# A change to a kernel

A Trainium2 kernel in raw Bass. Each change is traced through the code before it is run; then its result is given, and at the end why.

## The inputs

From the reference program:

~~~python
D_MODEL = 1024
BATCH = 1
SEQ = 2048
DEPTH = 1
CHUNK = 64
D_MIX = D_MODEL
DN_HEADS = 4
DN_HEAD_DIM = 128
DN_WIDTH = DN_HEADS * DN_HEAD_DIM
SHORT_CONV = 4
CONF_WIDTH = D_MIX - DN_WIDTH
CONF_KERNEL = 31
C_IN = 4 * DN_WIDTH + 2 * DN_HEADS + 2 * CONF_WIDTH
N_GROUPS = 4
EXPERTS_PER_GROUP = 8
N_EXPERTS = N_GROUPS * EXPERTS_PER_GROUP
TOP_K = 2
D_EXPERT = 512
MOE_BLOCK = 128
EPS = 1e-6
kernel_name = 'hybrid_deltanet_conformer_hiermoe'
_drawn_inputs = setup_inputs
def setup_inputs(seed: int = 0) -> dict:
    key = jax.random.key(seed)
    ks = jax.random.split(key, 21)
    f32 = jnp.float32
    def nrm(k, shape, scale):
        return jax.random.normal(k, shape, f32) * scale
    def gain(k, shape):
        return 1.0 + 0.01 * jax.random.normal(k, shape, f32)
    x = nrm(ks[0], (BATCH, SEQ, D_MODEL), 1.0)
    norm_mix = gain(ks[1], (DEPTH, D_MODEL))
    w_in = nrm(ks[2], (DEPTH, D_MODEL, C_IN), D_MODEL ** -0.5)
    conv_qkv = nrm(ks[3], (DEPTH, SHORT_CONV, 3 * DN_WIDTH), SHORT_CONV ** -0.5)
    a_log = jnp.log(jax.random.uniform(ks[4], (DEPTH, DN_HEADS), f32, 1.0, 16.0))
    dt = jnp.exp(jax.random.uniform(ks[5], (DEPTH, DN_HEADS), f32, math.log(1e-3), math.log(1e-1)))
    dt_bias = dt + jnp.log(-jnp.expm1(-dt))
    o_norm = gain(ks[6], (DEPTH, DN_HEAD_DIM))
    w_dw = nrm(ks[7], (DEPTH, CONF_KERNEL, CONF_WIDTH), CONF_KERNEL ** -0.5)
    b_dw = nrm(ks[8], (DEPTH, CONF_WIDTH), 0.01)
    ln_g = gain(ks[9], (DEPTH, CONF_WIDTH))
    ln_b = nrm(ks[10], (DEPTH, CONF_WIDTH), 0.01)
    w_out = nrm(ks[11], (DEPTH, D_MIX, D_MODEL), D_MIX ** -0.5)
    norm_ffn = gain(ks[12], (DEPTH, D_MODEL))
    w_rg = nrm(ks[13], (DEPTH, D_MODEL, N_GROUPS), D_MODEL ** -0.5)
    b_rg = nrm(ks[14], (DEPTH, N_GROUPS), 0.01)
    w_re = nrm(ks[15], (DEPTH, D_MODEL, N_EXPERTS), D_MODEL ** -0.5)
    b_re = nrm(ks[16], (DEPTH, N_EXPERTS), 0.01)
    w_gate = nrm(ks[17], (DEPTH, N_EXPERTS, D_MODEL, D_EXPERT), D_MODEL ** -0.5)
    w_up = nrm(ks[18], (DEPTH, N_EXPERTS, D_MODEL, D_EXPERT), D_MODEL ** -0.5)
    w_down = nrm(ks[19], (DEPTH, N_EXPERTS, D_EXPERT, D_MODEL), D_EXPERT ** -0.5)
    norm_final = gain(ks[20], (D_MODEL,))
    return {'x': x, 'norm_mix': norm_mix, 'w_in': w_in, 'conv_qkv': conv_qkv, 'a_log': a_log,
            'dt_bias': dt_bias, 'o_norm': o_norm, 'w_dw': w_dw, 'b_dw': b_dw, 'ln_g': ln_g,
            'ln_b': ln_b, 'w_out': w_out, 'norm_ffn': norm_ffn, 'w_rg': w_rg, 'b_rg': b_rg,
            'w_re': w_re, 'b_re': b_re, 'w_gate': w_gate, 'w_up': w_up, 'w_down': w_down,
            'norm_final': norm_final}
def setup_inputs(seed=0):
    import zlib
    import numpy as np
    out = dict(_drawn_inputs(seed))
    spreads = {}
    factors = {'norm_mix': 2.817,
     'o_norm': 4.316,
     'b_dw': 3.367,
     'ln_g': 4.798,
     'ln_b': 5.158,
     'norm_ffn': 3.16,
     'b_rg': 3.976,
     'b_re': 3.71,
     'norm_final': 5.895}
    for name, (base, spread) in spreads.items():
        noise = np.random.default_rng([zlib.crc32(name.encode()), seed]).standard_normal(out[name].shape)
        drawn = base * np.exp(spread * noise) if base else spread * noise
        out[name] = __import__('jax').numpy.asarray(drawn.astype(out[name].dtype))
    for name, factor in factors.items():
        out[name] = (out[name] * factor).astype(out[name].dtype)
    return out
~~~

## The kernel

This version passes the check below. Parts that the changes do not touch are left out, as marked.

~~~python
from contextlib import ExitStack
import concourse.bass as bass
from concourse import mybir
F32 = mybir.dt.float32
I32 = mybir.dt.int32
U32 = mybir.dt.uint32
ACT = mybir.ActivationFunctionType
ALU = mybir.AluOpType
AX = mybir.AxisListType
P = 128
D = 1024
SEQ = 2048
KD = D // P
H = 4
DN = H * P
CF = D - DN
DN_COLS = 4 * DN + 2 * H
SHORT = 4
G_TOK = 256
NG = SEQ // G_TOK
NT = SEQ // P
LEVELS = 7
EPS = 1e-6
EXP_LN = "natural_log_exp_and_others"
# ... lines 25 to 27 left out
N_GROUPS = 4
EXP_PER_GROUP = 8
N_EXP = N_GROUPS * EXP_PER_GROUP
N_LOGIT = N_GROUPS + N_EXP
C_ID, C_TRI, C_STRICT, C_ONES, C_LVL = 0, 1, 2, 3, 4
N_CONST = 4 + LEVELS
class Signal:
    def __init__(self, sem, per=1, lead=1):
        self.sem, self.per, self.lead = sem, per, lead
    def after(self, eng, rnd, k=None):
        k = self.per if k is None else k
        eng.wait_ge(self.sem, rnd * self.per + k + self.lead)
def bcast(ap, n):
    return ap.unsqueeze(len(ap.shape)).to_broadcast([*ap.shape, n])
def mid(ap, n):
    return ap.unsqueeze(1).to_broadcast([ap.shape[0], n, ap.shape[1]])
def deltanet_pass(nc, ctx, env):
    x, w_in, y_dnT = env["x"], env["w_in"], env["y_dnT"]
    consts, banks = env["consts"], env["banks"]
    own = ctx.enter_context(ExitStack())
    def sb(name, shape, dt=F32):
        return own.enter_context(nc.sbuf_tensor(name, shape, dt))
# ... lines 50 to 63 stand in the diff
    xr = sb("x_rstd", [P, 2])
    hT = sb("hT", [P, KD, G_TOK])
    U = sb("u_raw", [P, 12, G_TOK + SHORT - 1])
    QKV = [sb(f"qkv{i}", [P, 12, G_TOK]) for i in range(2)]
    ZS = [sb(f"silu_z{i}", [P, 2, DN]) for i in range(2)]
# ... lines 69 to 112 left out
    sem = env["sem"]
    PIECES = [(4 * DN, DN_COLS)] + [(n * DN, (n + 1) * DN) for n in range(4)]
    weights_in = [sem(f"p1_weights_in{n}") for n in range(len(PIECES))]
    params_in = sem("p1_params_in")
    x_in = Signal(sem("p1_x_in"), 16)
    y_out = Signal(sem("p1_y_out"), 16)
    once = sem("p1_once")
    bank_full = sem("p1_bank_full")
    bank_taken = sem("p1_bank_taken")
    x_sq = Signal(sem("p1_x_squared"), 2)
    x_ln = Signal(sem("p1_x_ln"))
    x_rs = Signal(sem("p1_x_rstd"))
    x_nrm = Signal(sem("p1_x_normed"), 2)
# ... lines 126 to 131 left out
    z_exp = Signal(sem("p1_z_exp"))
    z_silu = Signal(sem("p1_z_silu"), 3)
# ... lines 134 to 182 left out
    def units(g):
# ... lines 184 to 192 left out
        if g < NG - 1:
            order += ["z0", "z1"]
        return {name: n for n, name in enumerate(order)}
    U_ITER = len(units(1))
    U_FIRST = len(units(-1)) + len(units(0))
    ONCE = 1 + 2 + LEVELS - 2
# ... lines 199 to 205 stand in the diff
                self.bp = (like * U_ITER + U_FIRST - U_ITER) % 2
            else:
                self.base = self.bp = 0 if like < 0 else len(units(-1))
        def bank(self, name):
# ... lines 210 to 215 left out
        def full(self, eng, name):
            eng.wait_ge(bank_full, self.base + self.u[name] + 1 + 1)
        def taken(self, eng, name):
            eng.wait_ge(bank_taken, self.base + self.u[name] + 1 + 1)
    last = Iter(NG - 1, NG - 1)
    last.base, last.bp, last.u = last.base + len(last.u), (last.bp + len(last.u)) % 2, {"y1": 0}
# ... lines 222 to 229 left out
    def tok(g, j=0, n=G_TOK):
        return bass.ds(g * G_TOK + j * P, n)
    def sp(eng):
        eng.dma_start(nm_bc[:, :], env["norm_mix"].partition_broadcast(P)).then_inc(params_in, 16)
        eng.dma_start(convw[:, :, :], env["conv_qkvT"]).then_inc(params_in, 16)
        eng.dma_start(onorm[:, :], env["o_norm"].rearrange("(p a) -> p a", a=1)).then_inc(params_in, 16)
# ... lines 236 to 242 stand in the diff
        def body(it):
# ... lines 244 to 249 stand in the diff
        def store_y(g):
            eng.dma_start(y_dnT[:, tok(g)].rearrange("(h p) t -> p h t", p=P), yT[:, :, :]).then_inc(y_out.sem, 16)
        over_groups(eng, body)
        last.taken(eng, "y1")
        store_y(NG - 1)
    def pe(eng):
        def transposes(it):
            for n in range(4):
                j, half = n // 2, n % 2
                it.open_bank(eng, f"h{n}")
                if half == 0:
                    x_nrm.after(eng, it.g + 1, j + 1)
                for q in range(4):
                    k = half * 4 + q
                    ins = eng.transpose(it.bank(f"h{n}")[:, q * P:(q + 1) * P], xt[:, j, k * P:(k + 1) * P], ident)
                ins.then_inc(bank_full, 1)
        def quarters(it):
# ... lines 267 to 271 left out
            dst = it.bank("ba")
# ... lines 273 to 276 left out
            ins.then_inc(bank_full, 1)
            yield
            for b in range(6):
# ... lines 280 to 282 left out
                dst = it.bank(f"c{b}")
                for q in range(4):
# ... lines 285 to 289 left out
                    if q == 3:
                        ins.then_inc(bank_full, 1)
                    yield
            for j in range(2):
# ... lines 294 to 296 left out
                dst = it.bank(f"z{j}")
                for q in range(4):
# ... lines 299 to 301 left out
                    if q == 3:
                        ins.then_inc(bank_full, 1)
                    yield
        def y_transpose(it, g, j):
# ... lines 306 to 309 left out
            ins.then_inc(bank_full, 1)
# ... lines 311 to 401 left out
        def body(it):
            quarter = quarters(it) if it.fill else iter(())
            fill = lambda: next(quarter, None)
# ... lines 405 to 416 left out
    def act(eng):
        def norm(group):
            eng.wait_ge(x_in.sem, group * 16 + 16 + 1)
# ... lines 420 to 428 left out
        def take_h(it):
            for n in range(4):
                j, half = n // 2, n % 2
# ... lines 432 to 434 left out
        def take(it, name):
            if not it.fill:
                return
            it.full(eng, name)
            src, nxt = it.bank(name), 1 - it.p
            if name == "ba":
                eng.activation(ba[:, :, :], src[:, 0:16].rearrange("p (j c) -> p j c", j=2), ACT.Copy).then_inc(bank_taken, 1)
            elif name[0] == "c":
                b = int(name[1])
                if b == 0:
                    hist.after(eng, it.g)
                eng.activation(U[:, 2 * b:2 * b + 2, SHORT - 1:], src[:, :].rearrange("p (c t) -> p c t", c=2),
                               ACT.Copy).then_inc(bank_taken, 1)
            else:
                j = int(name[1])
                if it.chain and j == 0:
                    y_rows.after(eng, it.g * 2 - 1)
                eng.activation(ZS[nxt][:, j, :], src[:, :], ACT.Copy).then_inc(bank_taken, 1)
# ... lines 453 to 468 left out
        def tile(it, j):
# ... lines 470 to 484 left out
            if j == 0:
# ... lines 486 to 490 left out
                eng.activation(ez[:, :, :], ZS[it.p][:, :, :], ACT.Exp, scale=-1.0).then_inc(z_exp.sem, 1)
# ... lines 492 to 514 left out
            eng.activation(osq[:, :, :], o[:, :, :], ACT.Square).then_inc(o_sq.sem, 1)
# ... lines 516 to 548 left out
        eng.wait_ge(params_in, 16 * 5)
# ... lines 550 to 552 left out
    def dve(eng):
        def normed(group, tiles=(0, 1)):
            x_rs.after(eng, group)
            for j in tiles:
                eng.scalar_tensor_tensor(out=xt[:, j, :], in0=xt[:, j, :], scalar=xr[:, j:j + 1], in1=nm_bc[:, :],
                                         op0=ALU.mult, op1=ALU.mult).then_inc(x_nrm.sem, 1)
        def convolve(it, b, half):
            if not it.fill:
                return
            n = it.g + 1
            dst = QKV[1 - it.p]
            if half == 0:
                it.taken(eng, f"c{b}")
                if b == 0 and it.chain:
                    ks_full.after(eng, it.g * 2 - 1)
            for tap in (2 * half, 2 * half + 1):
                for c in (2 * b, 2 * b + 1):
                    src = U[:, c, tap:tap + G_TOK]
                    w = convw[:, tap, c:c + 1]
                    if tap == 0:
                        eng.tensor_scalar(dst[:, c, :], src, w, None, ALU.mult).then_inc(conv.sem, 1)
                    else:
                        conv.after(eng, n, b * 8 + 2 * (tap - 1) + c % 2 + 1)
                        eng.scalar_tensor_tensor(out=dst[:, c, :], in0=src, scalar=w, in1=dst[:, c, :],
                                                 op0=ALU.mult, op1=ALU.add).then_inc(conv.sem, 1)
            if b == 5 and half == 1:
                eng.tensor_copy(U[:, :, 0:SHORT - 1], U[:, :, G_TOK:]).then_inc(hist.sem, 1)
        def gates_in(it):
            n = it.g + 1
            it.taken(eng, "ba")
            eng.tensor_tensor(ga[:, 0], ba[:, :, H:2 * H], mid(dtb[:, :], 2), ALU.add).then_inc(gate_a.sem, 1)
# ... lines 584 to 586 left out
        def gates_out(it):
# ... lines 588 to 590 left out
            eng.tensor_scalar(ge[:, 0], ge[:, 0], 1.0, None, ALU.add).then_inc(gate_g.sem, 1)
            eng.tensor_tensor(ga[:, 2], ga[:, 2], ge[:, 2], ALU.add).then_inc(gate_g.sem, 1)
            gate_g.after(eng, n, 2)
            eng.reciprocal(beta[p][:, :, :], ge[:, 0]).then_inc(gate_g.sem, 1)
            eng.tensor_tensor(gt[p][:, :, :], ga[:, 2], mid(nega[:, :], 2), ALU.mult).then_inc(gate_g.sem, 1)
        def tile(it, j):
# ... lines 597 to 628 left out
            eng.tensor_tensor(T_[:, :, :], mid(ident, H), Aoff[0][:, :, :], ALU.subtract).then_inc(inv.sem, 1)
            a0T_full.after(eng, T)
            eng.tensor_tensor(M[:, :, :], mid(ident, H), B0, ALU.subtract).then_inc(inv.sem, 1)
            if j == 1:
                convolve(it, 3, 0)
            for l in range(1, LEVELS):
# ... lines 635 to 651 left out
                if j == 0 and l >= 2:
                    convolve(it, (l - 2) // 2, l % 2)
                if j == 1 and l == 1:
                    convolve(it, 3, 1)
                    if it.fill:
                        gates_in(it)
                if j == 1 and 2 <= l <= 5:
# ... lines 659 to 666 stand in the diff
            eng.tensor_tensor(vd[:, :, :], vh[:, :, :], bcast(dec, P), ALU.mult).then_inc(vd_in.sem, 1)
            if j == 0:
                convolve(it, 2, 1)
            o2_full.after(eng, T)
            o_q.after(eng, T)
            eng.tensor_tensor(o[:, :, :], o[:, :, :], B0, ALU.add).then_inc(o_sum.sem, 1)
            ds_full.after(eng, T)
            st_dec.after(eng, T)
            eng.tensor_tensor(S[:, :, :], S[:, :, :], B1, ALU.add).then_inc(state.sem, 1)
# ... lines 676 to 678 left out
            eng.tensor_reduce(oss[:, :], osq[:, :, :], AX.X, ALU.add).then_inc(o_red.sem, 1)
            o_rs.after(eng, T)
            if j == 0:
                eng.wait_ge(bank_full, it.base + 1)
            elif it.y_before:
                it.full(eng, "y1")
            eng.tensor_tensor(Y[j][:, :, :], o[:, :, :], bcast(ors[:, :], P), ALU.mult).then_inc(y_rows.sem, 1)
            y_rows.after(eng, T, 1)
# ... lines 687 to 699 stand in the diff
            eng.tensor_tensor(S[:, :, :], S[:, :, :], bcast(egl, P), ALU.mult).then_inc(st_dec.sem, 1)
        def body(it):
            if it.chain:
# ... lines 703 to 716 left out
        eng.wait_ge(params_in, 16 * 5)
# ... lines 718 to 722 left out
    def pool(eng):
        def tile(it, j):
            T = it.g * 2 + j
            d_exp.after(eng, T)
            eng.tensor_tensor(Du[:, :, :], Du[:, :, :], mid(tri, H), ALU.mult).then_inc(du_mask.sem, 1)
            a_mat.after(eng, T)
            vhat_full.after(eng, T - 1)
            for l in range(LEVELS):
                eng.tensor_tensor(Aoff[l][:, :, :], A[:, :, :], mid(const(C_LVL + l), H), ALU.mult).then_inc(a_lvl.sem, 1)
# ... lines 732 to 736 left out
    def started(name, program):
        def run(eng):
            for s in ahead[name]:
                eng.sem_inc(s.sem if isinstance(s, Signal) else s, 1)
# ... lines 741 to 744 left out
def conformer_pass(nc, ctx, env):
    x, w_in, w_out = env["x"], env["w_in"], env["w_out"]
    consts, banks, eps = env["consts"], env["banks"], env["eps"]
    own = ctx.enter_context(ExitStack())
    def sb(name, shape, dt=F32):
# ... lines 750 to 768 stand in the diff
    hT = sb("hT2", [P, KD, G_TOK])
    sg = sb("glu_sigmoid", [P, CB, G_TOK])
    G = [sb(f"glu{i}", [P, CB, HIST + G_TOK]) for i in range(2)]
    C = [sb(f"conv_out{i}", [P, CB, G_TOK]) for i in range(2)]
# ... lines 773 to 776 left out
    res = sb("residual", [P, 2, D])
    x2 = [sb(f"x_mixed{i}", [P, 2, D]) for i in range(2)]
    x2ss = sb("x_mixed_sumsq", [P, 2])
    x2rs = sb("x_mixed_rstd", [P, 2])
    h2 = sb("h_ffn", [P, 2, D])
    h2T = sb("h_ffnT", [P, KD, G_TOK])
    logits = env["logits"]
    v4 = lambda b: b[:, :].rearrange("p (h n) -> p h n", h=4)
# ... lines 785 to 804 stand in the diff
    hist = Signal(sem("p2_history"))
    ahead = dict(
        sync=[x_in, ydn_in, res_in, x2_out, h2_out],
        tensor=[h_full, glu_full, mean_full, var_full, out_full, h2_full, log_full],
        scalar=[x_sq, x_ln, x_rs, h_taken, h2_taken, c_sq, v_ln, v_rs, silu_c, sigm, x2_sq, x2_ln, x2_rs],
        vector=[x_nrm, h2_nrm, centred, c_nrm, glu, conv, x2_sum, logit, hist],
# ... lines 811 to 813 left out
        def __init__(self, s, parity, steady=False):
# ... lines 815 to 819 left out
    def over_steps(eng, body):
# ... lines 821 to 825 left out
        for s in range(NG - 2, NG + 2):
            body(Step(s, s % 2))
    def tok(g, j=0, n=G_TOK):
        return bass.ds(g * G_TOK + j * P, n)
    def by_tile(dram, g):
        return dram[tok(g), :].rearrange("(j p) d -> p j d", p=P)
# ... lines 832 to 848 stand in the diff
                h_full.after(eng, s + 1)
                load_x(s + 2)
            if it.out:
                if it.steady or s >= 2:
                    x2_sum.after(eng, s - 2)
                eng.dma_start(ydn[:, :, :], env["y_dnT"][:, tok(s - 1)].rearrange("(h p) t -> p h t", p=P)).then_inc(ydn_in.sem, 16)
                eng.dma_start(res[:, :, :], by_tile(x, s - 1)).then_inc(res_in.sem, 16)
            if it.logits:
                h2_nrm.after(eng, s - 2)
                eng.dma_start(by_tile(env["h_rows"], s - 2), h2[:, :, :]).then_inc(h2_out.sem, 16)
            if it.out:
# ... lines 860 to 869 stand in the diff
        def transposes(g, src, full, waits, ready):
            for n in range(4):
# ... lines 872 to 887 stand in the diff
                    ins = eng.matmul(ring[b][:, part * G_TOK:(part + 1) * G_TOK], w_cf[:, k, c * P:(c + 1) * P],
                                     hT[:, k, :], start=(k == 0), stop=(k == KD - 1))
# ... lines 890 to 903 stand in the diff
                    centred.after(eng, s - 2)
                for b in range(CB):
                    ins = eng.matmul(mean_v, mean_w[:, :], C[1 - it.p][:, b, :], start=(b == 0), stop=(b == CB - 1))
                ins.then_inc(mean_full.sem, 1)
# ... lines 908 to 922 stand in the diff
                    v_ln.after(eng, s - 2)
                for b in range(CB):
                    ins = eng.matmul(var_v, mean_w[:, :], csq[:, b, :], start=(b == 0), stop=(b == CB - 1))
                ins.then_inc(var_full.sem, 1)
            if it.proj:
                for b in range(1, 4):
                    glu_unit(it, b)
            def out_tile(j):
                for half in range(2):
                    if j == 1:
                        x2_sum.after(eng, s - 1, half + 1)
                    elif it.steady or s >= 2:
                        x2_sum.after(eng, s - 2, 3 + half)
                    for k in range(KD):
                        y = ydn if k < CB else ycf
                        ins = eng.matmul(outb[half][:, :], y[:, k % CB, j * P:(j + 1) * P],
                                         w_o[:, k, half * HALF:(half + 1) * HALF], start=(k == 0), stop=(k == KD - 1))
                    ins.then_inc(out_full.sem, 1)
# ... lines 941 to 956 stand in the diff
        def x_norm(g):
            x_in.after(eng, g)
            for j in range(2):
                x_sq.after(eng, g, j)
                eng.activation(junk[:, :], xt[:, j, :], ACT.Square, accum_out=xss[:, j:j + 1]).then_inc(x_sq.sem, 1)
            x_sq.after(eng, g)
            eng.activation(xr[:, :], xss[:, :], ACT.Ln, bias=eps[:, 0:1], scale=1.0 / D).then_inc(x_ln.sem, 1)
            x_ln.after(eng, g)
            eng.activation(xr[:, :], xr[:, :], ACT.Exp, scale=-0.5).then_inc(x_rs.sem, 1)
        def take(g, full, dst, sig):
            for n in range(4):
# ... lines 968 to 992 stand in the diff
                eng.activation(vrs[:, :], var_v, ACT.Ln, bias=eps[:, 0:1]).then_inc(v_ln.sem, 1)
                v_ln.after(eng, s - 1)
                eng.activation(vrs[:, :], vrs[:, :], ACT.Exp, scale=-0.5).then_inc(v_rs.sem, 1)
                eng.preload_act_table_set(SILU)
                c_nrm.after(eng, s - 1)
                if it.steady or s >= 2:
# ... lines 999 to 1002 left out
            if it.proj:
                eng.preload_act_table_set(SIGMOID)
                for b in range(CB):
                    glu_full.after(eng, s + 1, b + 1)
# ... lines 1007 to 1024 stand in the diff
        def normed(g):
            x_rs.after(eng, g)
            for j in range(2):
                eng.scalar_tensor_tensor(out=xt[:, j, :], in0=xt[:, j, :], scalar=xr[:, j:j + 1], in1=nm_bc[:, :],
                                         op0=ALU.mult, op1=ALU.mult).then_inc(x_nrm.sem, 1)
        def glu_unit(it, b):
            if not it.proj:
                return
            g = it.s + 1
            sigm.after(eng, g, b + 1)
            if b == 0 and (it.steady or it.s >= 0):
                if it.steady or it.s >= 1:
                    conv.after(eng, it.s - 1)
                hist.after(eng, it.s)
            eng.tensor_tensor(G[1 - it.p][:, b, HIST:], ring[b][:, 0:G_TOK], sg[:, b, :], ALU.mult).then_inc(glu.sem, 1)
        def convolve(it, t0, n):
            if not it.conv:
                return
            src, dst = G[it.p], C[it.p]
            if t0 == 0:
                glu.after(eng, it.s)
                if it.steady or it.s >= 1:
                    hist.after(eng, it.s - 1)
                if it.steady or it.s >= 2:
                    silu_c.after(eng, it.s - 2)
            for tap in range(t0, t0 + n):
                for b in range(CB):
                    w = taps[:, tap, b:b + 1]
                    if tap == 0:
                        ins = eng.tensor_scalar(dst[:, b, :], src[:, b, tap:tap + G_TOK], w, cols[:, 0, b:b + 1],
                                                ALU.mult, ALU.add)
                    else:
                        conv.after(eng, it.s, CB * (tap - 1) + b + 1)
# ... lines 1058 to 1075 stand in the diff
                x2_rs.after(eng, s - 2)
                if it.steady or s >= 3:
                    h2_out.after(eng, s - 3)
                    h2_full.after(eng, s - 3)
                for j in range(2):
                    eng.scalar_tensor_tensor(out=h2[:, j, :], in0=x2[it.p][:, j, :], scalar=x2rs[:, j:j + 1],
                                             in1=nf_bc[:, :], op0=ALU.mult, op1=ALU.mult).then_inc(h2_nrm.sem, 1)
            if it.out:
                mean_full.after(eng, s - 1)
                c = C[1 - it.p]
                eng.tensor_tensor(c[:, :, :], c[:, :, :], mid(mean_v, CB), ALU.subtract).then_inc(centred.sem, 1)
            if it.conv and it.proj:
                glu.after(eng, s)
                if it.steady or s >= 1:
# ... lines 1090 to 1100 stand in the diff
                centred.after(eng, s - 1)
# ... lines 1102 to 1125 stand in the diff
            for s in ahead[name]:
                eng.sem_inc(s.sem, 1)
            program(eng)
        return run
# ... lines 1130 to 1132 left out
SLOTS = N_EXP * SEQ
FAR = -1e30
ENTRY = 2
def router_pass(nc, ctx, env):
    consts, banks, logits = env["consts"], env["banks"], env["logits"]
    own = ctx.enter_context(ExitStack())
    NGr, NE = N_GROUPS, EXP_PER_GROUP
    def sb(name, shape, dt=F32):
        return own.enter_context(nc.sbuf_tensor(name, shape, dt))
# ... lines 1142 to 1164 left out
    fill = sb("r_fill", [P, SLOTS // P + 2, ENTRY], I32)
# ... lines 1166 to 1170 left out
    base = sb("r_base", [P, N_EXP])
    step = sb("r_step", [P, N_EXP])
# ... lines 1173 to 1176 left out
    sem = env["sem"]
# ... lines 1178 to 1186 left out
    def dve(eng):
# ... lines 1188 to 1213 left out
        for k in range(2):
            src = e8 if k == 0 else e8b
# ... lines 1216 to 1271 left out
        src, name = nbf, "nbf"
        for i in range(5):
            s, dst = 1 << i, bs[i % 2]
# ... lines 1275 to 1277 left out
            src, name = dst, f"bs{i}"
        need(name)
        op("base", eng.tensor_tensor(base[:, :], src[:, :], nbf[:, :], ALU.subtract))
# ... lines 1281 to 1285 left out
        op("step", eng.tensor_scalar(step[:, 1:], nbf[:, 0:N_EXP - 1], -float(P), float(SEQ), ALU.mult, ALU.add))
# ... lines 1287 to 1336 left out
def expert_pass(nc, ctx, env):
# ... lines 1338 to 1342 left out
    HALF = D // 2
    def sb(name, shape, dt=F32):
        return own.enter_context(nc.sbuf_tensor(name, shape, dt))
# ... lines 1346 to 1361 left out
    sem = env["sem"]
    w_in = [sem(f"m_weight_halves{k}_in") for k in range(2)]
# ... lines 1364 to 1380 left out
        for i, src in enumerate((env["w_gate"], env["w_up"], env["w_down"])):
# ... lines 1382 to 1438 left out
    def act(eng):
# ... lines 1440 to 1445 left out
        with eng.Fori(0, n_blocks(eng)) as i:
# ... lines 1447 to 1456 left out
            eng.activation(y[:, 0:HALF], bY[0][:, :], ACT.Identity, scale=e_cur[:, 1:2].bitcast(F32)).then_inc(y_a.sem, 1)
    def dve(eng):
# ... lines 1459 to 1467 left out
        with eng.Fori(0, n_blocks(eng)) as i:
# ... lines 1469 to 1487 left out
            eng.tensor_scalar(y[:, HALF:], bY[1][:, :], e_cur[:, 1:2].bitcast(F32), None, ALU.mult).then_inc(y_v.sem, 1)
    def pool(eng):
        def settle():
            eng.sem_inc(steps_begun, 1)
        def entries(slot):
            eng.dma_start(e_far[:, :], env["table"][bass.ds(slot, P), :]).then_inc(ent_in.sem, 16)
        def gather(i):
            e_moved.after(eng, i)
            settle()
            eng.indirect_dma_start(out=xg[:, :], out_offset=None, in_=env["h_rows"][:, :],
                                   in_offset=bass.IndirectOffsetOnAxis(ap=e_next[:, 0:1].bitcast(U32), axis=0)).then_inc(rows_in.sem, 16)
# ... lines 1499 to 1504 left out
        with eng.Fori(0, n_blocks(eng)) as i:
# ... lines 1506 to 1511 left out
            eng.indirect_dma_start(out=env["x_rows"][:, :], out_offset=bass.IndirectOffsetOnAxis(ap=e_cur[:, 0:1].bitcast(U32), axis=0),
                                   in_=y[:, :], in_offset=None, compute_op=ALU.add).then_inc(stored.sem, 16)
# ... lines 1514 to 1527 left out
def final_pass(nc, ctx, env):
    own = ctx.enter_context(ExitStack())
    F = 2
    NF = NT // F
    def sb(name, shape, dt=F32):
        return own.enter_context(nc.sbuf_tensor(name, shape, dt))
    nfin = sb("norm_final_rows", [P, D])
    xf = [sb(f"final_x{n}", [P, F, D]) for n in range(NF)]
    junk = sb("final_junk", [P, D])
    ss = [sb(f"final_sumsq{n}", [P, F]) for n in range(NF)]
    sem = env["sem"]
    w_in, out = sem("f_weight_in"), sem("f_out")
    x_in = [sem(f"f_x_in{n}") for n in range(NF)]
# ... lines 1541 to 1543 left out
    def sp(eng):
        for n in range(NF):
            eng.dma_start(xf[n][:, :, :], rows(env["x_rows"], n)).then_inc(x_in[n], 16)
            if n == 0:
                eng.dma_start(nfin[:, :], env["norm_final"].partition_broadcast(P)).then_inc(w_in, 16)
# ... lines 1549 to 1552 left out
    def act(eng):
        eng.preload_act_table_set(EXP_LN)
        for n in range(NF):
            eng.wait_ge(x_in[n], 16)
            for j in range(F):
                if n or j:
                    eng.wait_ge(sq, F * n + j)
                eng.activation(junk[:, :], xf[n][:, j, :], ACT.Square, accum_out=ss[n][:, j:j + 1]).then_inc(sq, 1)
            eng.wait_ge(sq, F * (n + 1))
            eng.activation(ss[n][:, :], ss[n][:, :], ACT.Ln, bias=env["eps"][:, 0:1], scale=1.0 / D).then_inc(ln, 1)
            eng.wait_ge(ln, n + 1)
            eng.activation(ss[n][:, :], ss[n][:, :], ACT.Exp, scale=-0.5).then_inc(rs, 1)
    def dve(eng):
        eng.wait_ge(w_in, 16)
# ... lines 1567 to 1573 left out
def build(nc, t):
    with ExitStack() as ctx:
        count = [0]
        def sem(name):
            count[0] += 1
            return ctx.enter_context(nc.semaphore(name))
        env = dict(t)
        env["sem"] = sem
        env["consts"] = ctx.enter_context(nc.sbuf_tensor("consts", [P, N_CONST * P], F32))
        env["eps"] = ctx.enter_context(nc.sbuf_tensor("eps", [P, 1], F32))
        env["banks"] = [ctx.enter_context(nc.psum_tensor(f"bank{i}", [P, 512], F32)) for i in range(8)]
        env["consts_in"] = sem("consts_in")
        env["eps_in"] = sem("eps_in")
        env["g_hist0"] = sem("p2_history_of_first")
        env["logits"] = ctx.enter_context(nc.sbuf_tensor("logits", [P, NT, N_LOGIT], F32))
        env["meta"] = ctx.enter_context(nc.sbuf_tensor("block_table", [P, 2 * N_EXP + N_BLOCK + 2], I32))
# ... lines 1590 to 1601 stand in the diff
        passes.append(programs)
        own.close()
        own, programs = expert_pass(nc, ctx, env)
        passes.append(programs)
        own.close()
# ... lines 1607 to 1678 left out
def kernel(**inputs):
# ... lines 1680 to 1704 left out
    t["y_dnT"] = nc.dram_tensor("y_dnT", (DN, SEQ), F32).ap()
# ... lines 1706 to 1713 left out
~~~

## The check

Each version is built for the chip and then run in the instruction-level simulator with its race detector on. The run must end, and the outputs must be finite and agree with the reference within bounds. A version can fail by a data race, a semaphore race, a deadlock, NaN or inf, wrong values, a read of memory that it has not written, or a refusal by the build. The simulator fills memory that was never written with NaN and refuses most reads of bytes that still belong to an earlier tile. The race detector takes semaphore waits and drains, with what follows from them, as order. Queue order serves between TensorE's matmuls and transposes, except in the row-tile case below; on another engine it does not order a compute instruction's write after an earlier compute instruction's read, whatever the distance. It also counts as data races, when nothing orders them, two engines on one PSUM bank and 32-partition quadrant, reads included; two matmuls from different row tiles of one tiling mode into one bank and quadrant; and two Pool instructions in which different Q7 cores both read or both write the same 16 partitions, the cores being counted from each operand's start partition. A wait on an engine's compute instruction covers its earlier compute instructions. Most reads of SBUF or PSUM bytes last written under another tensor's name are refused, padding included.

## Change 1, to the kernel above

~~~diff
--- before.py
+++ after.py
@@ -50,14 +50,13 @@
     def const(c):
         return consts[:, c * P:(c + 1) * P]
     ident, tri, ones = const(C_ID), const(C_TRI), const(C_ONES)
-    w_sb = sb("w_dn", [P, KD, DN_COLS])
-    nm_bc = sb("norm_mix_rows", [P, D])
+    w_sb = env["weights"][:, :].rearrange("p (k c) -> p k c", k=KD)
+    nm_bc, xt = env["norm_mix_rows"], env["x_group"]
     convw = sb("conv_taps", [P, SHORT, 12])
     onorm = sb("o_norm_col", [P, 1])
     dtb = sb("dt_bias_rows", [P, H])
     nega = sb("neg_a_rows", [P, H])
     eps = env["eps"]
-    xt = sb("x_group", [P, 2, D])
     junk = sb("square_junk", [P, D])
     ez = junk[:, :].rearrange("p (j n) -> p j n", j=2)
     xss = sb("x_sumsq", [P, 2])
@@ -199,7 +198,7 @@
     class Iter:
         def __init__(self, g, like):
             self.g, self.p = g, like % 2
-            self.chain, self.fill, self.norm, self.y_before = like >= 0, like < NG - 1, like < NG - 2, like > 0
+            self.chain, self.fill, self.norm, self.y_before = like >= 0, like < NG - 1, like < NG - 1, like > 0
             self.u = units(like)
             if like > 0:
                 self.base = g * U_ITER + (U_FIRST - U_ITER)
@@ -236,7 +235,8 @@
         eng.dma_start(dtb[:, :], env["dt_bias"].partition_broadcast(P)).then_inc(params_in, 16)
         eng.dma_start(nega[:, :], env["a_log"].partition_broadcast(P)).then_inc(params_in, 16)
         def load_x(g):
-            eng.dma_start(xt[:, :, :], x[tok(g), :].rearrange("(j p) d -> p j d", p=P)).then_inc(x_in.sem, 16)
+            eng.dma_start(xt[:, :, :], x[tok(0 if isinstance(g, int) and g == NG else g), :]
+                          .rearrange("(j p) d -> p j d", p=P)).then_inc(x_in.sem, 16)
         load_x(0)
         for piece, (lo, hi) in enumerate(PIECES):
             eng.dma_start(w_sb[:, :, lo:hi], w_in[:, lo:hi].rearrange("(k p) c -> p k c", p=P)).then_inc(weights_in[piece], 16)
@@ -244,6 +244,12 @@
             if it.norm:
                 it.full(eng, "h3")
                 load_x(it.g + 2)
+            if not it.fill:
+                eng.wait_ge(bank_full, it.base + 1)
+                for k in range(KD):
+                    eng.dma_start(env["w_cf"][:, k, :], w_in[k * P:(k + 1) * P, DN_COLS:]).then_inc(env["w_cf_in"], 16)
+                for k in range(KD):
+                    eng.dma_start(env["w_o"][:, k, :], env["w_out"][k * P:(k + 1) * P, :]).then_inc(env["w_o_in"], 16)
             if it.y_before:
                 it.taken(eng, "y1")
                 store_y(it.g - 1)
@@ -659,8 +665,8 @@
                     convolve(it, 4 + (l - 2) // 2, l % 2)
                 if j == 1 and l == 3 and it.fill:
                     gates_out(it)
-                if j == 0 and l == 1:
-                    silu_z(it)
+                if j == 0 and l <= 3:
+                    silu_z(it, l)
                 if l == 3:
                     st_dec_op(T, egl)
             vh_in.after(eng, T)
@@ -687,13 +693,17 @@
             z_silu.after(eng, it.g)
             eng.tensor_tensor(Y[j][:, :, :], Y[j][:, :, :], ZS[it.p][:, j, :].rearrange("p (h n) -> p h n", h=H),
                               ALU.mult).then_inc(y_rows.sem, 1)
-        def silu_z(it):
-            z_exp.after(eng, it.g)
-            eng.tensor_scalar(ez[:, :, :], ez[:, :, :], 1.0, None, ALU.add).then_inc(z_silu.sem, 1)
-            z_silu.after(eng, it.g, 1)
-            eng.reciprocal(ez[:, :, :], ez[:, :, :]).then_inc(z_silu.sem, 1)
-            z_silu.after(eng, it.g, 2)
-            eng.tensor_tensor(ZS[it.p][:, :, :], ZS[it.p][:, :, :], ez[:, :, :], ALU.mult).then_inc(z_silu.sem, 1)
+        def silu_z(it, step):
+            if step == 1:
+                z_exp.after(eng, it.g)
+                ins = eng.tensor_scalar(ez[:, :, :], ez[:, :, :], 1.0, None, ALU.add)
+            else:
+                z_silu.after(eng, it.g, step - 1)
+                if step == 2:
+                    ins = eng.reciprocal(ez[:, :, :], ez[:, :, :])
+                else:
+                    ins = eng.tensor_tensor(ZS[it.p][:, :, :], ZS[it.p][:, :, :], ez[:, :, :], ALU.mult)
+            ins.then_inc(z_silu.sem, 1)
         def st_dec_op(T, egl):
             ks_full.after(eng, T)
             state.after(eng, T - 1)
@@ -750,19 +760,18 @@
         return own.enter_context(nc.sbuf_tensor(name, shape, dt))
     ident = consts[:, C_ID * P:(C_ID + 1) * P]
     ones = consts[:, C_ONES * P:(C_ONES + 1) * P]
+    N_PARAMS = 5
     HIST = CONF_TAPS - 1
     CB = CF // P
     HALF = D // 2
-    w_cf = sb("w_cf", [P, KD, 2 * CF])
-    w_o = sb("w_out_rows", [P, KD, D])
+    w_cf, w_o = env["w_cf"], env["w_o"]
+    nm_bc, xt = env["norm_mix_rows"], env["x_group"]
     w_r = sb("w_router", [P, KD, N_LOGIT])
     b_r = sb("b_router_rows", [P, N_LOGIT])
-    nm_bc = sb("norm_mix_rows2", [P, D])
     nf_bc = sb("norm_ffn_rows", [P, D])
     taps = sb("dw_taps", [P, CONF_TAPS, CB])
     cols = sb("cf_columns", [P, 3, CB])
     mean_w = sb("mean_weights", [P, P])
-    xt = sb("x2_group", [P, 2, D])
     junk = sb("square_junk2", [P, D])
     xss = sb("x2_sumsq", [P, 2])
     xr = sb("x2_rstd", [P, 2])
@@ -785,20 +794,20 @@
     ring, outb, bStat, bLog = banks[0:4], banks[4:6], banks[6], banks[7]
     mean_v, var_v = bStat[:, 0:G_TOK], bStat[:, G_TOK:2 * G_TOK]
     sem = env["sem"]
-    params_in, w_cf_in, w_o_in = sem("p2_params_in"), sem("p2_wcf_in"), sem("p2_wout_in")
+    params_in, w_cf_in, w_o_in = sem("p2_params_in"), env["w_cf_in"], env["w_o_in"]
     mean_w_in = sem("p2_mean_weights")
-    x_in, ydn_in, res_in = Signal(sem("p2_x_in"), 16), Signal(sem("p2_ydn_in"), 16), Signal(sem("p2_res_in"), 16)
+    x_in, ydn_in, res_in = Signal(sem("p2_x_in"), 16, 1 - 16), Signal(sem("p2_ydn_in"), 16), Signal(sem("p2_res_in"), 16)
     x2_out, h2_out = Signal(sem("p2_x2_out"), 16), Signal(sem("p2_h2_out"), 16)
     h_full, glu_full = Signal(sem("p2_h_full"), 4), Signal(sem("p2_glu_full"), 4)
     mean_full, var_full = Signal(sem("p2_mean_full")), Signal(sem("p2_var_full"))
     out_full = Signal(sem("p2_out_full"), 4)
     h2_full, log_full = Signal(sem("p2_h2_full"), 4), Signal(sem("p2_logits_full"))
-    x_sq, x_ln, x_rs = Signal(sem("p2_x_sq"), 2), Signal(sem("p2_x_ln")), Signal(sem("p2_x_rstd"))
+    x_sq, x_ln, x_rs = Signal(sem("p2_x_sq"), 2, 1 - 2), Signal(sem("p2_x_ln"), 1, 0), Signal(sem("p2_x_rstd"), 1, 0)
     h_taken, h2_taken = Signal(sem("p2_h_taken"), 4), Signal(sem("p2_h2_taken"), 4)
     c_sq, v_ln, v_rs = Signal(sem("p2_c_sq")), Signal(sem("p2_v_ln")), Signal(sem("p2_v_rstd"))
     silu_c, sigm = Signal(sem("p2_silu"), 4), Signal(sem("p2_sigmoid"), 4)
     x2_sq, x2_ln, x2_rs = Signal(sem("p2_x2_sq"), 2), Signal(sem("p2_x2_ln")), Signal(sem("p2_x2_rstd"))
-    x_nrm, h2_nrm = Signal(sem("p2_x_normed"), 2), Signal(sem("p2_h2_normed"), 2)
+    x_nrm, h2_nrm = Signal(sem("p2_x_normed"), 2, 1 - 2), Signal(sem("p2_h2_normed"), 2)
     centred, c_nrm = Signal(sem("p2_centred")), Signal(sem("p2_c_normed"))
     glu, conv = Signal(sem("p2_glu"), 4), Signal(sem("p2_conv"), CONF_TAPS * 4)
     x2_sum, logit = Signal(sem("p2_x2_sum"), 4), Signal(sem("p2_logit"))
@@ -832,17 +841,13 @@
     def sp(eng):
         def load_x(g):
             eng.dma_start(xt[:, :, :], by_tile(x, g)).then_inc(x_in.sem, 16)
-        load_x(0)
-        for dst, src in ((nm_bc, env["norm_mix"].partition_broadcast(P)), (nf_bc, env["norm_ffn"].partition_broadcast(P)),
-                         (b_r, env["b_router"].partition_broadcast(P))):
+        h_full.after(eng, 0)
+        load_x(1)
+        for dst, src in ((nf_bc, env["norm_ffn"].partition_broadcast(P)), (b_r, env["b_router"].partition_broadcast(P))):
             eng.dma_start(dst[:, :], src).then_inc(params_in, 16)
         eng.dma_start(taps[:, :, :], env["w_dw"]).then_inc(params_in, 16)
         eng.dma_start(cols[:, :, :], env["cf_cols"]).then_inc(params_in, 16)
         eng.dma_start(w_r[:, :, :], env["w_router"].rearrange("(k p) n -> p k n", p=P)).then_inc(params_in, 16)
-        for k in range(KD):
-            eng.dma_start(w_cf[:, k, :], w_in[k * P:(k + 1) * P, DN_COLS:]).then_inc(w_cf_in, 16)
-        for k in range(KD):
-            eng.dma_start(w_o[:, k, :], w_out[k * P:(k + 1) * P, :]).then_inc(w_o_in, 16)
         def body(it):
             s = it.s
             if it.norm:
@@ -860,10 +865,7 @@
                 x2_sum.after(eng, s - 1)
                 eng.dma_start(by_tile(env["x_rows"], s - 1), x2[1 - it.p][:, :, :]).then_inc(x2_out.sem, 16)
         def first(it):
-            if not it.steady and it.s == -1:
-                h_full.after(eng, 0)
-                load_x(1)
-            else:
+            if it.steady or it.s > -1:
                 body(it)
         over_steps(eng, first)
     def pe(eng):
@@ -872,16 +874,13 @@
                 j, half = n // 2, n % 2
                 for w in waits:
                     w(n)
-                if half == 0:
+                if half == 0 and ready:
                     ready.after(eng, g, j + 1)
                 for q in range(4):
                     k = half * 4 + q
                     ins = eng.transpose(ring[n][:, q * P:(q + 1) * P], src[:, j, k * P:(k + 1) * P], ident)
                 ins.then_inc(full.sem, 1)
         def glu_unit(it, b):
-            g = it.s + 1
-            if it.logits:
-                h2_taken.after(eng, it.s - 2, b + 1)
             for part in range(2):
                 c = b + part * CB
                 for k in range(KD):
@@ -890,14 +889,6 @@
             ins.then_inc(glu_full.sem, 1)
         def body(it):
             s = it.s
-            if it.logits:
-                if it.steady or s <= NG - 2:
-                    free = [lambda n: h_taken.after(eng, s + 1, n + 1)]
-                elif s == NG - 1:
-                    free = [lambda n: glu.after(eng, NG - 1, n + 1)]
-                else:
-                    free = [lambda n: h2_taken.after(eng, s - 3, n + 1)]
-                transposes(s - 2, h2, h2_full, free, h2_nrm)
             if it.out:
                 conv.after(eng, s - 1)
                 if it.steady or s >= 2:
@@ -908,15 +899,6 @@
             if it.proj:
                 h_taken.after(eng, s + 1)
                 glu_unit(it, 0)
-            if it.logits:
-                h2_taken.after(eng, s - 2)
-                if it.steady or s >= 3:
-                    logit.after(eng, s - 3)
-                for j in range(2):
-                    for k in range(KD):
-                        ins = eng.matmul(bLog[:, j * N_LOGIT:(j + 1) * N_LOGIT], h2T[:, k, j * P:(j + 1) * P],
-                                         w_r[:, k, :], start=(k == 0), stop=(k == KD - 1))
-                ins.then_inc(log_full.sem, 1)
             if it.out:
                 c_sq.after(eng, s - 1)
                 if it.steady or s >= 2:
@@ -941,16 +923,32 @@
             if it.out:
                 if not it.steady and s == 1:
                     eng.wait_ge(w_o_in, 16 * KD)
+                    eng.wait_ge(params_in, 16 * N_PARAMS)
                 ydn_in.after(eng, s - 1)
                 silu_c.after(eng, s - 1)
                 out_tile(0)
-            if it.norm:
-                transposes(s + 2, xt, h_full, [lambda n: glu.after(eng, s + 1, n + 1)], x_nrm)
+            if it.logits:
+                free = (lambda n: glu.after(eng, s + 1, n + 1)) if it.proj else (lambda n: h2_taken.after(eng, s - 3, n + 1))
+                transposes(s - 2, h2, h2_full, [free], h2_nrm)
             if it.out:
                 out_tile(1)
-        eng.wait_ge(params_in, 16 * 6)
+            if it.norm:
+                if it.logits:
+                    free = lambda n: h2_taken.after(eng, s - 2, n + 1)
+                else:
+                    free = lambda n: glu.after(eng, s + 1, n + 1)
+                transposes(s + 2, xt, h_full, [free], x_nrm)
+            if it.logits:
+                h2_taken.after(eng, s - 2)
+                if it.steady or s >= 3:
+                    logit.after(eng, s - 3)
+                for j in range(2):
+                    for k in range(KD):
+                        ins = eng.matmul(bLog[:, j * N_LOGIT:(j + 1) * N_LOGIT], h2T[:, k, j * P:(j + 1) * P],
+                                         w_r[:, k, :], start=(k == 0), stop=(k == KD - 1))
+                ins.then_inc(log_full.sem, 1)
         eng.wait_ge(mean_w_in, 1)
-        transposes(0, xt, h_full, [], x_nrm)
+        transposes(0, xt, h_full, [], None)
         eng.wait_ge(w_cf_in, 16 * KD)
         over_steps(eng, body)
     def act(eng):
@@ -968,25 +966,26 @@
                 j, half = n // 2, n % 2
                 full.after(eng, g, n + 1)
                 eng.activation(dst[:, 4 * half:4 * half + 4, j * P:(j + 1) * P], v4(ring[n]), ACT.Copy).then_inc(sig.sem, 1)
+        def square_x2(it, j):
+            g = it.s - 1
+            x2_sum.after(eng, g, 2 * j + 2)
+            x2_sq.after(eng, g, j)
+            if it.logits and j == 0:
+                x2_rs.after(eng, g - 1)
+            eng.activation(junk[:, :], x2[1 - it.p][:, j, :], ACT.Square, accum_out=x2ss[:, j:j + 1]).then_inc(x2_sq.sem, 1)
         def body(it):
             s = it.s
-            if not it.steady and s == -1:
-                eng.preload_act_table_set(EXP_LN)
-                x_norm(1)
             if it.logits:
                 x2_sq.after(eng, s - 2)
                 eng.activation(x2rs[:, :], x2ss[:, :], ACT.Ln, bias=eps[:, 0:1], scale=1.0 / D).then_inc(x2_ln.sem, 1)
                 x2_ln.after(eng, s - 2)
                 eng.activation(x2rs[:, :], x2rs[:, :], ACT.Exp, scale=-0.5).then_inc(x2_rs.sem, 1)
-            if it.norm and (it.steady or s != -1):
-                x_norm(s + 2)
-            if it.logits:
-                if it.steady or s >= 3:
-                    log_full.after(eng, s - 3)
-                take(s - 2, h2_full, h2T, h2_taken)
             if it.out:
                 centred.after(eng, s - 1)
                 eng.activation(csq[:, :, :], C[1 - it.p][:, :, :], ACT.Square).then_inc(c_sq.sem, 1)
+            if it.norm:
+                x_norm(s + 2)
+            if it.out:
                 var_full.after(eng, s - 1)
                 if it.steady or s >= 2:
                     c_nrm.after(eng, s - 2)
@@ -1007,18 +1006,18 @@
                     if it.conv:
                         glu.after(eng, s, b + 1)
                     eng.activation(sg[:, b, :], ring[b][:, G_TOK:], ACT.Sigmoid).then_inc(sigm.sem, 1)
+            eng.preload_act_table_set(EXP_LN)
+            if it.logits:
+                if it.steady or s >= 3:
+                    log_full.after(eng, s - 3)
+                take(s - 2, h2_full, h2T, h2_taken)
+            if it.out:
+                square_x2(it, 0)
             if it.norm:
                 take(s + 2, h_full, hT, h_taken)
-            eng.preload_act_table_set(EXP_LN)
             if it.out:
-                for j in range(2):
-                    x2_sum.after(eng, s - 1, 2 * j + 2)
-                    x2_sq.after(eng, s - 1, j)
-                    if it.logits and j == 0:
-                        x2_rs.after(eng, s - 2)
-                    eng.activation(junk[:, :], x2[1 - it.p][:, j, :], ACT.Square, accum_out=x2ss[:, j:j + 1]).then_inc(x2_sq.sem, 1)
+                square_x2(it, 1)
         eng.preload_act_table_set(EXP_LN)
-        x_norm(0)
         take(0, h_full, hT, h_taken)
         over_steps(eng, body)
     def dve(eng):
@@ -1058,18 +1057,17 @@
                         ins = eng.scalar_tensor_tensor(out=dst[:, b, :], in0=src[:, b, tap:tap + G_TOK], scalar=w,
                                                        in1=dst[:, b, :], op0=ALU.mult, op1=ALU.add)
                     ins.then_inc(conv.sem, 1)
-        def add_residual(it, j):
+        def add_residual(it, j, half):
             if not it.out:
                 return
             g = it.s - 1
-            if j == 0:
+            if j == 0 and half == 0:
                 res_in.after(eng, g)
                 if it.steady or it.s >= 3:
                     x2_out.after(eng, g - 2)
-            for half in range(2):
-                out_full.after(eng, g, 2 * j + half + 1)
-                cs = slice(half * HALF, (half + 1) * HALF)
-                eng.tensor_tensor(x2[1 - it.p][:, j, cs], outb[half][:, :], res[:, j, cs], ALU.add).then_inc(x2_sum.sem, 1)
+            out_full.after(eng, g, 2 * j + half + 1)
+            cs = slice(half * HALF, (half + 1) * HALF)
+            eng.tensor_tensor(x2[1 - it.p][:, j, cs], outb[half][:, :], res[:, j, cs], ALU.add).then_inc(x2_sum.sem, 1)
         def body(it):
             s = it.s
             if it.logits:
@@ -1090,11 +1088,6 @@
                     conv.after(eng, s - 1)
                 eng.tensor_copy(G[1 - it.p][:, :, 0:HIST], G[it.p][:, :, G_TOK:]).then_inc(hist.sem, 1)
             convolve(it, 0, 4)
-            if it.logits:
-                log_full.after(eng, s - 2)
-                eng.tensor_tensor(logits[:, bass.ds((s - 2) * 2, 2), :],
-                                  bLog[:, 0:2 * N_LOGIT].rearrange("p (j n) -> p j n", j=2), mid(b_r[:, :], 2),
-                                  ALU.add).then_inc(logit.sem, 1)
             if it.out:
                 v_rs.after(eng, s - 1)
                 c = C[1 - it.p]
@@ -1102,24 +1095,31 @@
                 eng.tensor_tensor(c[:, :, :], c[:, :, :], mid(vrs[:, :], CB), ALU.mult).then_inc(c_nrm.sem, 1)
             convolve(it, 4, 4)
             glu_unit(it, 0)
-            convolve(it, 8, 4)
+            convolve(it, 8, 3)
             glu_unit(it, 1)
-            convolve(it, 12, 3)
+            convolve(it, 11, 2)
             glu_unit(it, 2)
             if it.norm:
                 normed(s + 2)
-            convolve(it, 15, 5)
+            convolve(it, 13, 2)
             glu_unit(it, 3)
-            convolve(it, 20, 4)
-            add_residual(it, 0)
-            convolve(it, 24, 4)
-            add_residual(it, 1)
+            convolve(it, 15, 4)
+            add_residual(it, 0, 0)
+            convolve(it, 19, 4)
+            add_residual(it, 0, 1)
+            convolve(it, 23, 5)
+            add_residual(it, 1, 0)
             convolve(it, 28, 3)
+            add_residual(it, 1, 1)
+            if it.logits:
+                log_full.after(eng, s - 2)
+                eng.tensor_tensor(logits[:, bass.ds((s - 2) * 2, 2), :],
+                                  bLog[:, 0:2 * N_LOGIT].rearrange("p (j n) -> p j n", j=2), mid(b_r[:, :], 2),
+                                  ALU.add).then_inc(logit.sem, 1)
         eng.memset(G[0][:, :, 0:HIST], 0.0).then_inc(env["g_hist0"], 1)
         eng.wait_ge(env["g_hist0"], 1)
         eng.tensor_scalar(mean_w[:, :], ones, 1.0 / CF, None, ALU.mult).then_inc(mean_w_in, 1)
-        eng.wait_ge(params_in, 16 * 6)
-        normed(0)
+        eng.wait_ge(params_in, 16 * N_PARAMS)
         over_steps(eng, body)
     def started(name, program):
         def run(eng):
@@ -1590,12 +1590,21 @@
         over = [sem(f"pass{n}_over") for n in range(1, 5)]
         block = ctx.enter_context(nc.Block())
         passes = []
+        shared = ctx.enter_context(ExitStack())
+        env["weights"] = shared.enter_context(nc.sbuf_tensor("mixer_weights", [P, KD * DN_COLS], F32))
+        half = KD * 2 * CF
+        env["w_cf"] = env["weights"][:, 0:half].rearrange("p (k c) -> p k c", k=KD)
+        env["w_o"] = env["weights"][:, half:half + KD * D].rearrange("p (k c) -> p k c", k=KD)
+        env["norm_mix_rows"] = shared.enter_context(nc.sbuf_tensor("norm_mix_rows", [P, D], F32))
+        env["x_group"] = shared.enter_context(nc.sbuf_tensor("x_group", [P, 2, D], F32))
+        env["w_cf_in"], env["w_o_in"] = sem("p2_wcf_in"), sem("p2_wout_in")
         own, programs = deltanet_pass(nc, ctx, env)
         passes.append(programs)
         own.close()
         own, programs = conformer_pass(nc, ctx, env)
         passes.append(programs)
         own.close()
+        shared.close()
         weights = ctx.enter_context(ExitStack())
         env["expert_w"] = [weights.enter_context(nc.sbuf_tensor(f"expert_w{k}", [P, 3, KD * 512], F32)) for k in range(2)]
         own, programs = router_pass(nc, ctx, env)
~~~

### Trace

1. Hunks in order.
 - `w_sb`, `nm_bc` and `xt` come from `env`.
 - `Iter.norm` becomes `like < NG - 1`.
 - `load_x(8)` rereads group 0.
 - The last SP iteration loads `w_cf` and `w_o` into the shared weights.
 - `silu_z` is spread over l = 1, 2, 3.
 - Conformer: shared buffers, `N_PARAMS = 5`, new leads on `x_in`, `x_sq`, `x_ln`, `x_rs`, `x_nrm`.
 - SP prologue: no load of group 0, no `w_cf` or `w_o` loads.
 - PE: h2 transposes move between the two out tiles, x transposes after them, logit matmuls last.
 - ACT: `x_norm` follows csq; `square_x2` is split around the takes.
 - DVE: taps regrouped, residual in four pieces, logits last.
 - `build`: the shared stack.

2. Shared weights, sizes. DN_COLS = 4·512+8 = 2056, so the tensor has 8·2056 = 16448 columns. `w_cf` takes 8·1024 = 8192, and `w_o` takes 8192 to 16384. Both fit. `own` closes before `shared`, so a stack order holds. Pass 2 grows by 64 columns, 256 bytes; no sum is needed.

3. Do the new weights overwrite columns that PE still reads? SP in iteration 7 waits `bank_full >= it.base + 1`. The lead is 1, so all `base` units of earlier iterations are complete. Iteration 7 has no fill (`like < NG - 1` is false), and PE takes `iter(())` there. The last projection matmuls (group 7) are units of iteration 6. The wait closes it.

4. Do their reads in pass 2 wait? PE has `eng.wait_ge(w_cf_in, 16 * KD)` = 128 before the steps, and `w_o_in` = 128 at s = 1. Eight DMAs of 16 each make exactly 128, so only the full sum passes, as the Trainium skill's page on DMA demands of a completion count. The bytes stay under the name `mixer_weights`.

5. Pass 1 group 8. In iteration 6, `it.full(eng, "h3")` says that group 7 is transposed, so `xt` is free. `it.g + 2` = 8 becomes tok(0) as long as g is a Python int; the old `norm` and `fill` already differed at 6 and 7, which requires those iterations peeled. `norm(8)` waits 8·16+17 = 145; the ninth load brings 9·16+1 = 145. The calls of `norm` and `normed` stand in omitted lines; by the printed signatures they are driven by the same flag. The result in `xt` is group 0 scaled by rstd and `norm_mix`, the same product as pass 2's former `normed(0)`.

6. Pass 2 reads it with `ready` None. The order against pass 1's DVE rests on the omitted pass barrier (`over`), which reused SBUF and PSUM banks need as well.

7. Leads, with one increment ahead. `x_in.after(1)` = 16+16-15 = 17, reached by load_x(1). `x_sq.after(1,0)` = 1, `(1,1)` = 2, full = 3: right. `x_ln.after(1)` = 2 and `x_rs.after(1)` = 2: right. `x_nrm.after(1,1)` = 2, `(1,2)` = 3: right. At g = 7, `x_in` needs 7·16+1 = 113; seven loads give 113. `h_full` still counts group 0.

8. load_x(1) overwrites `xt` after `h_full.after(eng, 0)` = 5, so after all four transposes. At s = -1 SP skips body, which would load group 1 again. Right.

9. `silu_z`: steps wait z_silu count 1, then 2; three increments remain. Could ACT wait for the full z_silu before it takes c0, while DVE at l = 2 waits in `convolve(it, 0, 0)` for `taken("c0")`? The printed ACT lines do not show where the junk reuse waits. The order there is in omitted lines and is left undecided.

10. Ring banks, s = 3: `glu_unit` writes group 4 after `h_taken(4)`. The h2 transposes (group 1) wait `glu(4, n+1)`, and glu itself waited sigm, so both readers are past. The x transposes (group 5) wait `h2_taken(1, n+1)`. At s = -1, 0, 1 there is no logits, and `glu(s+1)` is the last reader. At s = 6, proj is true and norm is false. At s = 7, the wait is h2_taken(4), whose data was the last in the ring; s = 8 and 9 follow the same way. No hole. The bank rule of the Trainium skill's PSUM page is kept by whole-bank waits.

11. hT: take(s+2) follows `h_full(s+2)`, issued after the glu matmuls of s+1 on PE. h2T: `log_full(s-3)`. bLog: `logit(s-3)`. bStat: mean at s waits all of conv(s-1), whose later taps DVE runs after `v_rs(s-2)`, so ACT's read of the variance is past.

12. Cycle in step s? ACT takes h2, then waits x2_sum 2. That needs out_full 1 and 2, from out tile 0, issued before the h2 transposes. Then it takes h, then needs x2_sum 4 from out tile 1. PE's out tile 1 needs x2_sum 1 and 2, available from DVE without ACT's later takes. Logit matmuls need h2_taken and, from the step before, `logit(s-3)`. DVE waits log_full last. PE's x transposes need x_nrm(s+2), placed before the residual on DVE, and its x_rs comes early on ACT. No cycle.

13. Taps: 4+4+3+2+2+4+4+5+3 = 31, with starts 0, 4, 8, 11, 13, 15, 19, 23, 28. Contiguous.

14. junk: `x_norm` ends past its squares by `x_sq.after`; x2 squares are waited at the next step's top by `x2_sq.after(s-2)`. x2ss is rewritten after `x2_rs(g-1)`. In square_x2, counts 2 and 4 match the four residual pieces. x2rs at the next Ln: ACT already passed `h2_full`, which follows h2_nrm.

15. x2 buffer at s: group s-1 overwrites s-3. Its h2 read on DVE is ordered through h2_nrm, PE and out_full; the store by `x2_out(g-2)`.

16. Tables: EXP_LN is set before the steps and at each body's end, so x_norm and the variance Ln find it; SILU and SIGMOID are loaded after. Params: nf_bc, b_r, taps, cols, w_r make 5·16 = 80. PE waits them at s = 1; its first `w_r` read is at s = 2. `nm_bc` was waited in pass 1.

17. Weighing: no fault is found in the printed lines. The riskiest new access is the write of `w_cf` over `w_sb` in iteration 7, closed by `wait_ge(bank_full, it.base + 1)`. What remains open is the omitted ACT order around z_silu and the omitted callers of `norm`. The forecast is a pass.

Verdict before the run: it passes the check (chance of passing: 82 in 100).

### Result

The version passed the check.

## Why change 1 passed

A near version deadlocked:

~~~text
DeadlockException: Deadlock detected!
simulate(): machine quiescent with 52 timeline(s) still parked — deadlock:
  core 0 I-11056: parked on SemWait { wait: SyncWait { sync_type: semaphore, id: 193, ant_name: Some("p2_silu"), wait_mode: sem_ge_imm, wait_value: Some(5), wait_reg: None }, receive_overhead_ns: 29 }
  core 0 I-2661: parked on SemWait { wait: SyncWait { sync_type: semaphore, id: 194, ant_name: Some("p2_sigmoid"), wait_mode: sem_ge_imm, wait_value: Some(10), wait_reg: None }, receive_overhead_ns: 11 }
[cut]
~~~

From that version to this one:

~~~diff
--- before.py
+++ after.py
@@ -1089,5 +1089,4 @@
                 eng.tensor_copy(G[1 - it.p][:, :, 0:HIST], G[it.p][:, :, G_TOK:]).then_inc(hist.sem, 1)
             convolve(it, 0, 4)
-            glu_unit(it, 0)
             if it.out:
                 v_rs.after(eng, s - 1)
@@ -1096,10 +1095,12 @@
                 eng.tensor_tensor(c[:, :, :], c[:, :, :], mid(vrs[:, :], CB), ALU.mult).then_inc(c_nrm.sem, 1)
             convolve(it, 4, 4)
+            glu_unit(it, 0)
+            convolve(it, 8, 3)
             glu_unit(it, 1)
-            convolve(it, 8, 4)
+            convolve(it, 11, 2)
             glu_unit(it, 2)
             if it.norm:
                 normed(s + 2)
-            convolve(it, 12, 3)
+            convolve(it, 13, 2)
             glu_unit(it, 3)
             convolve(it, 15, 4)
~~~

The riskiest place is DVE's order in the conformer body. ACT runs the SiLU stage first. It waits `c_nrm.after(eng, s - 1)`, and only later issues the sigmoids that raise `sigm`. DVE's `glu_unit(it, 0)` waits `sigm.after(eng, g, b + 1)`. It therefore has to follow the DVE instruction that ends in `.then_inc(c_nrm.sem, 1)`.

In the near version, `glu_unit(it, 0)` stood before `v_rs.after(eng, s - 1)` and before that increment. At s = 1, the first step with both out and proj, DVE waits for sigmoid 2·4+1+1 = 10. ACT waits for `c_nrm` 0+1+1 = 2, which DVE would raise only afterwards. The message shows `p2_sigmoid` at 10. It also shows `p2_silu` at 5 = 0+4+1, which matches PE's `silu_c.after(eng, s - 1)`. The engines behind the ids are likely, since the message does not name them, and the `c_nrm` wait is not in the printed part.

The passing version calls `glu_unit(it, 0)` after `convolve(it, 4, 4)`, behind the `c_nrm` increment, so ACT can proceed. The deciding rule comes from the code: each engine runs its stream in order, so a wait placed before an increment that its partner needs before it can raise the awaited semaphore closes a cycle. A chip would very likely hang the same way (not run).

The trace in hindsight. The forecast was right, but no step closed the decisive risk. Step 12 looks for cycles through the takes, the out tiles and the residual. It never follows `sigm` against `c_nrm`, and step 13 only adds up the taps.

Step 5, "the old `norm` and `fill` already differed at 6 and 7": the old flags were `like < NG - 2` and `like < NG - 1`, which differ at 6 only. At 7 both are false. Recounted, the other numbers hold.

Step 6 rested on the omitted pass barrier, step 5 on the omitted callers of `norm` and `normed`, and step 9 on omitted ACT lines. The pass settles those doubts for the simulator.

To carry over. When interleaved work is moved on one engine, check each moved wait against every increment that now comes after it on that engine. Ask whether the partner engine needs that increment before it can raise the awaited semaphore, starting with the first step in which both stages are active.
